# A change to a kernel

A Trainium2 kernel in raw Bass. Each change is traced through the code before it is run; then its result is given, and at the end why.

## The inputs

From the reference program:

~~~python
D_MODEL = 1024
BATCH = 1
SEQ = 512
DEPTH = 2
N_GROUPS = 4
GROUP_WIDTH = D_MODEL // N_GROUPS
D_MIX = N_GROUPS * GROUP_WIDTH
HEAD_DIM = 64
N_HEADS_G = GROUP_WIDTH // HEAD_DIM
RWKV_LORA = 32
RWKV_DECAY_SCALE = math.exp(-0.5)
RWKV_LNX_EPS = 64e-5
RWKV_IN = 3 * GROUP_WIDTH + 2 * RWKV_LORA
RWKV_COLS = RWKV_IN + GROUP_WIDTH
BRANCH_COLS = 4 * GROUP_WIDTH
W_IN_COLS = RWKV_COLS + 3 * BRANCH_COLS
CONV_WIDTH = 3
MOBA_BLOCK = 256
MOBA_TOPK = 3
MOBA_QBLOCK = 128
RET_CHUNK = 128
REL_BUCKETS = 32
REL_MAX_DIST = 128
NORM_EPS = 1e-6
kernel_name = "hymba_style_rwkv7_conv_moba_retnet_hybrid"
_drawn_inputs = setup_inputs
def setup_inputs(seed: int = 0) -> dict:
    key = jax.random.key(seed)
    ks = jax.random.split(key, 17)
    f32 = jnp.float32
    nrm = lambda k, shape: jax.random.normal(k, shape, f32)
    G, L = GROUP_WIDTH, RWKV_LORA
    return {
        "x": nrm(ks[0], (BATCH, SEQ, D_MODEL)),
        "norm_w": 1.0 + 0.02 * nrm(ks[1], (DEPTH, D_MODEL)),
        "w_in": nrm(ks[2], (DEPTH, D_MODEL, W_IN_COLS)) * D_MODEL ** -0.5,
        "w_out": nrm(ks[3], (DEPTH, D_MIX, D_MODEL)) * D_MIX ** -0.5,
        "rwkv_mu": jax.random.uniform(ks[4], (DEPTH, RWKV_IN), f32),
        "rwkv_w0": 0.5 * nrm(ks[5], (DEPTH, G)),
        "rwkv_w2": nrm(ks[6], (DEPTH, L, G)) * 0.5 * L ** -0.5,
        "rwkv_a0": 0.5 * nrm(ks[7], (DEPTH, G)),
        "rwkv_a2": nrm(ks[8], (DEPTH, L, G)) * 0.5 * L ** -0.5,
        "rwkv_k_k": 0.85 + 0.05 * nrm(ks[9], (DEPTH, G)),
        "rwkv_k_a": 1.0 + 0.05 * nrm(ks[10], (DEPTH, G)),
        "rwkv_r_k": 0.1 * nrm(ks[11], (DEPTH, N_HEADS_G, HEAD_DIM)),
        "rwkv_lnx_w": 1.0 + 0.02 * nrm(ks[12], (DEPTH, G)),
        "rwkv_lnx_b": 0.02 * nrm(ks[13], (DEPTH, G)),
        "conv_w": nrm(ks[14], (DEPTH, CONV_WIDTH, G)) * CONV_WIDTH ** -0.5,
        "rel_bias": 0.5 * nrm(ks[15], (REL_BUCKETS, N_HEADS_G)),
        "final_norm_w": 1.0 + 0.02 * nrm(ks[16], (D_MODEL,)),
    }
def setup_inputs(seed=0):
    import zlib
    import numpy as np
    out = dict(_drawn_inputs(seed))
    spreads = {}
    factors = {'rwkv_k_k': 8.0,
     'rwkv_lnx_w': 6.953,
     'rwkv_lnx_b': 6.882,
     'final_norm_w': 8.165,
     'rel_bias': 3.522}
    for name, (base, spread) in spreads.items():
        noise = np.random.default_rng([zlib.crc32(name.encode()), seed]).standard_normal(out[name].shape)
        drawn = base * np.exp(spread * noise) if base else spread * noise
        out[name] = __import__('jax').numpy.asarray(drawn.astype(out[name].dtype))
    for name, factor in factors.items():
        out[name] = (out[name] * factor).astype(out[name].dtype)
    return out
~~~

## The kernel

This version passes the check below. Parts that the changes do not touch are left out, as marked.

~~~python
import math
from contextlib import ExitStack
import numpy as np
import concourse.bass as bass
from concourse import mybir
F32 = mybir.dt.float32
F32R = mybir.dt.float32r
I32 = mybir.dt.int32
U8 = mybir.dt.uint8
ALU = mybir.AluOpType
ACT = mybir.ActivationFunctionType
AX_X = mybir.AxisListType.X
P = 128
DEPTH = 2
T = 512
D = 1024
G = 256
HEADS = 4
N = 64
NT = T // P
KT = D // P
# ... lines 22 to 32 left out
RAW, HI, LO = 2, 4, 4
# ... lines 34 to 42 left out
TILES = ["k0", "k1", "wa", "r0", "r1", "v0", "v1", "rwkv_g0", "rwkv_g1",
# ... lines 44 to 47 left out
OUT_SLOTS = [f"out{q}" for q in range(8)]
OUT_EARLY = (0, 1, 2, 4, 5, 6)
STREAM = TILES + OUT_SLOTS
# ... lines 51 to 68 left out
PARTS = ((0, 1), (2,), (3,))
# ... lines 70 to 76 left out
    out, at = [], 0
# ... lines 78 to 83 left out
def layer_steps():
# ... lines 85 to 93 left out
    last = [("copy", j) for j in ("mq0", "mq1", "mk0", "mk1", "mv0", "mv1")] + [("gate", "moba", 0), ("gate", "moba", 1)]
    last += [("conv_c", 0), ("conv_c", 1), ("conv_h", 0), ("conv_h", 1), ("conv_b", 0), ("conv_b", 1), ("gate", "conv", 0), ("gate", "conv", 1)]
    slots = 2 * len(last)
    mid, after = [[] for _ in range(slots)], [[] for _ in range(slots)]
# ... lines 98 to 139 left out
Y_ORDER = [6, 7, 4, 5, 0, 1, 2, 3]
# ... lines 141 to 145 left out
    layer = []
# ... lines 147 to 228 left out
def trunk_kernel(nc, x, norm_w, w_in, w_out, rwkv_mu, rwkv_w0, rwkv_w2, rwkv_a0, rwkv_a2, rwkv_k_k,
# ... lines 230 to 238 left out
        for name, bank, readers in names:
# ... lines 240 to 245 left out
        bank, nf, nr, readers = place[part, name]
# ... lines 247 to 250 left out
    with ExitStack() as ctx:
        def sb(name, shape, dt=F32):
            return ctx.enter_context(nc.sbuf_tensor(name, shape, dt))
        bank = [ctx.enter_context(nc.psum_tensor(f"bank{i}", [P, 512], F32)) for i in range(8)]
        XY = sb("x_or_y", [P, KT, T])
        act_hi = sb("act_hi", [P, KT, T], F32R)
        act_lo = sb("act_lo", [P, KT, T], F32R)
        w_raw = sb("w_raw", [P, RAW, KT, P])
        w_hi = sb("w_hi", [P, HI, KT, P], F32R)
        w_lo = sb("w_lo", [P, LO, KT, P], F32R)
        PG = 1040
        pages = sb("pages", [P, 25 * PG])
        cst = sb("constants", [P, N_CONST])
        lmask = sb("level_mask", [P, 2, len(LEVELS), CH], U8)
        bias = sb("bias", [P, HEADS, T])
# ... lines 266 to 272 stand in the diff
        stat_lo = sb("stat_lo", [P, 2, T], F32R)
        mean_r = sb("head_mean_r", [P, P], F32R)
        def page(i, n=1):
            return pages[:, i * PG:(i + n - 1) * PG + 1024]
        def pair(i):
            return page(i).rearrange("p (a t) -> p a t", a=2)
        def half(i, j):
            return pages[:, i * PG + 512 * j:i * PG + 512 * (j + 1)]
# ... lines 281 to 287 left out
        WA = page(10)[:, 0:T]
        WLOW, WSUM = half(10, 1)[0:2 * LORA], half(24, 1)[0:2 * LORA]
# ... lines 290 to 300 left out
        x_rows = XY[:].rearrange("p k t -> p (k t)").rearrange("p (t c) -> p t c", c=D)
        h_rows = lambda t, a: half(13 + t, a)
        norm_row = page(10)[0:1]
        first_pair = pages[:, 0:2 * D].rearrange("p (k r c) -> p k r c", k=KT, r=2)
        par_rows = page(24)[0:N_ROWS, 0:DEPTH * P].rearrange("r (l c) -> r l c", l=DEPTH)
        mask_words = page(11)[:, 0:2 * len(LEVELS) * CH].bitcast(I32)
        A_blk, T_blk, TT_blk, AT_prod = (page(6)[:, 256 * i:256 * (i + 1)].rearrange("p (i j) -> p i j", i=BLK) for i in range(4))
        zeros = pages[:, 9 * PG:10 * PG]
        eps_page = page(2)
# ... lines 310 to 316 stand in the diff
        Y1 = pair(24)
        CU = pages[:, 23 * PG:24 * PG].rearrange("p (a t) -> p a t", a=2)
        CA = pair(12)
        RST = half(24, 1)[:, 0:2 * 3 * N].rearrange("p (a c i) -> p a c i", a=2, c=NT - 1)
        LNS, RY, RSQ = pair(11), pair(8), pair(24)
        sem = {}
        def s(name):
            if name not in sem:
                sem[name] = ctx.enter_context(nc.semaphore(name))
            return sem[name]
        bank_full = [s(f"bank{i}_full") for i in range(8)]
        bank_read = [s(f"bank{i}_read") for i in range(8)]
        SIGNALS = {
            "root": NT, "rms": NT, "h_rows0": NT, "h_rows1": NT, "h_hi": 2 * NT, "out_used": len(OUT_EARLY),
            "sq_first": NT, "sq_base": 1, "sq_last": NT, "h_weighted": NT,
# ... lines 332 to 334 left out
            "ret_sq": 2, "ret_root": 2, "y_hi": KT, "y_split": KT, "y_conv": 2, "y_ret": 2, "y_rwkv": 2,
# ... lines 336 to 338 left out
        def at(name, layer, n=None):
            return s(name), layer * SIGNALS[name] + (SIGNALS[name] if n is None else n)
        def full(job, layer):
            b, nf, _, _ = locate(job, layer)
            return bank_full[b], nf + 1
        def read(job, layer, n=None):
            b, _, nr, readers = locate(job, layer)
            return bank_read[b], nr + (readers if n is None else n)
        def ps(job, layer):
            return bank[locate(job, layer)[0]]
        def done(job, layer):
            return bank_read[locate(job, layer)[0]]
# ... lines 351 to 367 left out
        def _(sp):
# ... lines 369 to 374 left out
            def load_weights(i):
                layer, j = divmod(i, n_stream)
                if i >= 2 + RAW:
                    sp.wait_ge(s("w_split"), i - RAW + 1)
# ... lines 379 to 443 left out
            def skew_bias():
# ... lines 445 to 448 left out
                load(bias[:, :, :], skewed[:, :, P - 1:P - 1 + T], "bias_back")
            i = 2 + RAW
            for layer in range(DEPTH):
                while i < (layer + 1) * n_stream:
                    j = i - layer * n_stream
                    if j == len(TILES) + 4:
                        sp.wait_ge(*full("moba_y1", layer))
                        weight = norm_w[layer + 1] if layer < DEPTH - 1 else final_norm_w
# ... lines 457 to 460 left out
                                sp.wait_ge(s("x_spill"), 16 * NT * layer)
                            load(x_rows[:, t, :], x_scratch[t] if layer > 0 else x[0, t * P:(t + 1) * P, :], f"x_back{t}")
                    if i == 9:
                        skew_bias()
                    if i == 12:
# ... lines 466 to 472 stand in the diff
                        for p in range(2):
                            sp.wait_ge(*read(f"bonus{p}", layer))
                        load(eps_page, ret_eps, "ret_eps")
                    load_weights(i)
                    i += 1
                if layer < DEPTH - 1:
                    for k in range(3):
                        load_weights(i)
                        i += 1
                    for t in range(NT):
# ... lines 483 to 489 stand in the diff
        @block.gpsimd
        def _(pool):
            pool.memset(par_rows, 0.0).then_inc(s("par_clear"), 1)
            pool.memset(zeros, 0.0).then_inc(s("zeros"), 1)
            H = KT // 2
            pool.wait_ge(s("const_a"), 16)
            n_stream = len(STREAM)
            for i in range(DEPTH * n_stream):
                if i >= HI:
                    before = divmod(i - HI, n_stream)
                    pool.wait_ge(*used(STREAM[before[1]], before[0]))
                lora = STREAM[i % n_stream] == "wa"
                n = 2 * LORA if lora else P
                for a in range(2):
                    k = slice(a * H, (a + 1) * H)
                    raw = raw_of(i, k, n)
                    if high_on_pool(i):
                        pool.wait_ge(*raw_in(i, a))
                        pool.tensor_tensor(w_hi[:, i % HI, k, 0:n], raw, const("one").unsqueeze(2).to_broadcast([P, H, n]), ALU.mult).then_inc(s("w_high_pool"), 1)
# ... lines 509 to 511 left out
                    low = w_hi[:, i % HI, k, n:2 * n] if lora else w_lo[:, i % LO, k, :]
                    ins = pool.tensor_tensor(low, raw, w_hi[:, i % HI, k, 0:n].bitcast(F32), ALU.subtract)
                ins.then_inc(s("w_split"), 1)
        @block.tensor
        def _(pe):
            mm = pe.matmul
# ... lines 518 to 522 left out
            def end(ins, job, layer):
                ins.then_inc(bank_full[locate(job, layer)[0]], 1)
            def turn(t, layer):
                for a in range(2):
                    pe.wait_ge(*at(f"h_rows{a}", layer, t + 1))
                    b = begin(f"h{t}{a}", layer - 1)
                    for j in range(NT):
                        ins = pe.transpose(b[:, j * P:(j + 1) * P], h_rows(t, a)[:, j * P:(j + 1) * P], ident)
                    end(ins, f"h{t}{a}", layer - 1)
            pe.wait_ge(s("const_a"), 16)
            pe.wait_ge(s("norm_loaded"), 16)
            for a in range(2):
                b = begin(f"nw{a}", -1)
                end(mm(b[:, :], const("one")[0:1, :].to_broadcast([1, P]), norm_row[:, a * T:(a + 1) * T], start=True, stop=True), f"nw{a}", -1)
# ... lines 537 to 543 stand in the diff
                def product(job, n):
                    i = layer * len(STREAM) + STREAM.index(job)
                    if n == 0:
                        pe.wait_ge(s("w_split"), i + 1)
                        begin(job, layer)
                    k = Y_ORDER[n] if job == LAST_TILE else n
                    b = ps(job, layer)
                    hi, lo = w_hi[:, i % HI, k, :], w_lo[:, i % LO, k, :]
                    mm(b[:, :], hi, act_hi[:, k, :], start=n == 0, stop=False)
                    if job != "wa":
                        mm(b[:, :], lo, act_hi[:, k, :], start=False, stop=False)
                    ins = mm(b[:, :], hi, act_lo[:, k, :], start=False, stop=n == KT - 1)
                    if job == LAST_TILE and n < KT - 1:
                        ins.then_inc(s("h_used"), 1)
                    if n == KT - 1:
                        end(ins, job, layer)
                def quarter(job, q):
                    in_quarters.add(job)
                    for n in range(q * KT // 4, (q + 1) * KT // 4):
                        product(job, n)
                def project(job):
                    if job not in in_quarters:
                        for n in range(KT):
                            product(job, n)
                def params():
                    pe.wait_ge(s("par_loaded"), 16 * 10)
                    for l in range(DEPTH):
                        b = begin(f"params{l}", -1)
                        end(pe.transpose(b[:, 0:N_ROWS], par_rows[:, l, :], ident[0:N_ROWS, 0:N_ROWS]), f"params{l}", -1)
                def k_part(job, first, ns):
                    i = layer * len(STREAM) + STREAM.index(job)
                    b = ps(job, layer)
                    cols = slice(first * P, (first + 2) * P)
                    for n in ns:
                        if first == 0 and n == 0:
                            pe.wait_ge(s("w_split"), i + 1)
# ... lines 580 to 583 left out
                        hi, lo = w_hi[:, i % HI, n, :], w_lo[:, i % LO, n, :]
# ... lines 585 to 698 left out
                def attend_scores(u):
# ... lines 700 to 704 left out
                    for qb, c0, w in unit_blocks(u):
                        last = qb == PARTS[u % len(PARTS)][-1]
# ... lines 707 to 839 left out
                def retain_values(p):
# ... lines 841 to 850 left out
                    for c in range(1, NT):
                        ts = slice(c * P, (c + 1) * P)
                        for hh in range(2):
                            hr = slice(64 * hh, 64 * hh + 64)
                            ins = mm(yb[hr, ts], RST[hr, p, c - 1, :], RQ[hr, p, ts], start=False, stop=c == NT - 1, skip_group_check=True)
                    end(ins, f"ret_y{p}", layer)
                def ln_var():
# ... lines 858 to 864 left out
                def out_rows(q, ts):
                    i = layer * len(STREAM) + len(TILES) + q
                    a, pair = divmod(q, 4)
                    hi, lo = (w[:, i % n].rearrange("p k c -> p (k c)") for w, n in ((w_hi, HI), (w_lo, LO)))
                    pe.wait_ge(s("w_split"), i + 1)
                    for j in range(2):
                        k = Y_ORDER[2 * pair + j]
                        wc = slice(j * T, (j + 1) * T)
                        if a == 0:
                            pe.wait_ge(*at("y_split", layer, 2 * pair + j + 1))
                        for t in ts:
                            tc = slice(t * P, (t + 1) * P)
                            first, last = pair == 0 and j == 0, pair == 3 and j == 1
                            b = begin(f"o{a}_{t}", layer) if first else ps(f"o{a}_{t}", layer)
                            mm(b[:, :], act_hi[:, k, tc], hi[:, wc], start=first, stop=False)
                            mm(b[:, :], act_hi[:, k, tc], lo[:, wc], start=False, stop=False)
                            ins = mm(b[:, :], act_lo[:, k, tc], hi[:, wc], start=False, stop=last)
                            if last:
                                end(ins, f"o{a}_{t}", layer)
                    return ins
                def out(q):
                    ins = out_rows(q, ROW_ORDER)
                    if q in OUT_EARLY:
                        ins.then_inc(s("out_used"), 1)
                def out_end():
                    for t in (0, 1):
                        for q in (5, 6, 7):
                            out_rows(q, [t])
                    if layer < DEPTH - 1:
                        turn(0, layer + 1)
                    out_rows(5, [2, 3]).then_inc(s("out_used"), 1)
                    out_rows(6, [2])
                    if layer < DEPTH - 1:
                        turn(1, layer + 1)
                    out_rows(7, [2])
                    out_rows(6, [3]).then_inc(s("out_used"), 1)
                    out_rows(7, [3])
                run = dict(k_pair=k_pair, quarter=quarter, shift=shift, copy=copy, gate=gate, conv_c=conv_c, conv_h=conv_h,
                           conv_b=conv_b, kk_square=kk_square, lora=lora, bonus=bonus, to_rows=to_rows, scores=scores,
                           inverse_x=inverse_x, inverse_y=inverse_y, inverse_yt=inverse_yt, attend_scores=attend_scores,
                           attend_turn=attend_turn, attend_values=attend_values, chunk_b=chunk_b, chunk_uw=chunk_uw, chunk_gh=chunk_gh, chunk_q=chunk_q, chunk_y1=chunk_y1,
                           chain=chain, chunk_y=chunk_y, retain_state=retain_state, retain_scores=retain_scores, retain_values=retain_values,
                           ln_var=ln_var, ret_stat=ret_stat, out=out, out_end=out_end)
                for name, *args in STEPS:
                    if name in run:
                        run[name](*args)
        @block.scalar
        def _(act):
            go = act.activation
            act.wait_ge(s("const_a"), 16)
            go(small[:, 24:25], const("eps")[:, 0:1], ACT.Sqrt)
            def high(t, layer):
                for a in range(2):
                    act.wait_ge(*full(f"h{t}{a}", layer - 1))
                    go(act_hi[:, a * NT:(a + 1) * NT, t * P:(t + 1) * P], ps(f"h{t}{a}", layer - 1)[:, :].rearrange("p (k c) -> p k c", c=P), ACT.Copy)\
                        .then_inc(s("h_hi"), 1)
            for two in (0, 2):
                for t in (two, two + 1):
                    act.wait_ge(s(f"x_loaded{t}"), 16)
                    go(page(12), page(17 + t), ACT.Square, scale=D ** -0.5, accum_out=mean_sq[:, t:t + 1]).then_inc(s("x_mean"), 1)
                    act.wait_ge(s("x_mean"), t + 1)
                    go(root[:, t:t + 1], mean_sq[:, t:t + 1], ACT.Sqrt, bias=const("eps")[:, 0:1]).then_inc(s("root"), 1)
                for t in (two, two + 1):
                    high(t, 0)
            for l in range(DEPTH):
                act.wait_ge(*full(f"params{l}", -1))
                go(par[:, l, :], ps(f"params{l}", -1)[:, 0:N_ROWS], ACT.Copy).then_inc(done(f"params{l}", -1), 1)
            def weight_high(job, layer):
                i = layer * len(STREAM) + STREAM.index(job) + HI
                if i >= DEPTH * len(STREAM) or high_on_pool(i):
# ... lines 935 to 938 left out
                for a in range(2):
                    k = slice(a * KT // 2, (a + 1) * KT // 2)
                    go(w_hi[:, i % HI, k, 0:n], w_raw[:, i % RAW, k, 0:n], ACT.Copy).then_inc(s("w_high"), 1)
            for layer in range(DEPTH):
                def shift(job):
# ... lines 944 to 949 left out
                    if job == "wa":
                        go(WLOW, ps(job, layer)[n:2 * n, :], ACT.Copy).then_inc(done(job, layer), 1)
                        act.wait_ge(*read(job, layer))
                        go(dst[0:n], WSUM, ACT.Identity, scale=der[0:n, layer, c:c + 1]).then_inc(s("wa_scaled"), 1)
                    else:
                        go(dst[0:n], ps(job, layer)[0:n, :], ACT.Identity, scale=der[0:n, layer, c:c + 1]).then_inc(done(job, layer), 1)
                    weight_high(job, layer)
                def kk_input():
                    for p in range(2):
# ... lines 959 to 961 left out
                        go(stat_hi[:, p, :], K[:, p, :], ACT.Square, scale=par[:, layer, KKP + p:KKP + p + 1]).then_inc(s("kk_high"), 1)
                        go(KN[:, p, :], K[:, p, :], ACT.Square, scale=par[:, layer, KKP + p:KKP + p + 1]).then_inc(s("kk_sq"), 1)
                def kk_norm():
                    for p in range(2):
                        act.wait_ge(*full(f"kk{p}", layer))
                        go(KN[:, p, :], ps(f"kk{p}", layer)[:, :], ACT.Sqrt, scale=64.0).then_inc(done(f"kk{p}", layer), 1)
# ... lines 968 to 970 left out
                def lora():
                    for p in range(2):
                        for z, dst, c in (("zw", TH, HW0), ("za", TA, HA0)):
                            act.wait_ge(*full(f"{z}{p}", layer))
                            go(dst[:, p, :], ps(f"{z}{p}", layer)[:, :], ACT.Tanh, scale=0.5, bias=der[:, layer, c + p:c + p + 1])\
                                .then_inc(done(f"{z}{p}", layer), 1)
                def decay_exp():
                    for p in range(2):
                        act.wait_ge(*at("decay_sum", layer, p + 1))
                        src = TH[:, p, :].rearrange("p (c t) -> p c t", t=CH)
                        go(Pd[:, p, :, 1:CH + 1], src, ACT.Exp, scale=-0.5 * DECAY).then_inc(s("decay_exp"), 1)
                        go(PI[:, p, :], TH[:, p, :], ACT.Exp, scale=0.5 * DECAY).then_inc(s("decay_exp"), 1)
                def factors(part):
                    for p in range(2) if part == 2 else ():
                        act.wait_ge(*full(f"kk{p}", layer))
                        act.wait_ge(*at("rkv", layer, p + 1))
                        go(stat_hi[:, p, :], R[:, p, :], ACT.Copy).then_inc(s("rkv_high"), 1)
                def gate(group, p):
# ... lines 989 to 993 left out
                    go(XY[:, k, :], ps(job, layer)[:, :], ACT.Tanh, scale=0.5).then_inc(done(job, layer), 1)
                    weight_high(job, layer)
                def copy(job):
# ... lines 997 to 1009 left out
                    go(dst, ps(job, layer)[:, :], ACT.Copy).then_inc(done(job, layer), 1)
                    weight_high(job, layer)
                def to_rows(what):
                    for p in range(2) if what != "rv" else ():
# ... lines 1014 to 1016 left out
                        if what == "alp":
# ... lines 1018 to 1020 left out
                            ins.then_inc(done(job, layer), 1)
                        else:
                            if what == "mv":
                                act.wait_ge(*read(f"ret_ms{1}", layer))
                            go(rows[what][:, :, p * P:(p + 1) * P], src.rearrange("p (t c) -> p t c", t=NT), ACT.Copy).then_inc(done(job, layer), 1)
                def inverse_x(n):
                    for g in range(2):
# ... lines 1028 to 1030 left out
                        go(Xm[:, g], ps(f"x{n}_{g}", layer)[:, :].rearrange("p (j c) -> p j c", j=2 * HEADS), ACT.Copy)\
                            .then_inc(done(f"x{n}_{g}", layer), 1)
                def attend_scores(u):
                    e = unit_first(u)
                    for hh in range(2):
                        for j, (qb, c0, w) in enumerate(unit_blocks(u)):
# ... lines 1037 to 1039 left out
                            go(pb, pb, ACT.Exp, bias=row_max[:, n:n + 1], accum_out=row_sum[:, n:n + 1]).then_inc(s("prob"), 1)
                def attend_turn(u):
                    w = sum(w for _, _, w in unit_blocks(u))
                    for hh in range(2):
                        act.wait_ge(*full(f"pt{u}_{hh}", layer))
                        go(PT[:, hh, 0:w], ps(f"pt{u}_{hh}", layer)[:, 0:w], ACT.Copy).then_inc(done(f"pt{u}_{hh}", layer), 1)
                def conv_b(p):
                    weight_high(f"cb{p}", layer)
                def conv_h(p):
# ... lines 1049 to 1051 left out
                    go(CA[:, p, :], CU[:, p, 0:T], ACT.Copy, scale=par[:, layer, CONVW + p:CONVW + p + 1]).then_inc(s("conv_tap"), 1)
                def conv_c(p):
# ... lines 1054 to 1056 left out
                    go(CU[:, p, 2:T + 2], ps(f"cc{p}", layer)[:, :], ACT.Copy).then_inc(done(f"cc{p}", layer), 1)
                    weight_high(f"cc{p}", layer)
                def chunk_b():
                    blocks = BA.rearrange("p (g o h) x i -> p o g h x i", o=2, h=HEADS)
                    for odd in range(2):
                        act.wait_ge(*full(f"b{odd}", layer))
                        go(blocks[:, odd, :, :, 0, :], ps(f"b{odd}", layer)[:, :].rearrange("p (g h c) -> p g h c", g=2, h=HEADS), ACT.Copy)\
                            .then_inc(done(f"b{odd}", layer), 1)
                def chunk_uw():
                    for t in range(NT):
                        act.wait_ge(*full(f"uw{t}", layer))
                        go(UW[:, t * HEADS:(t + 1) * HEADS, :, :],
                           ps(f"uw{t}", layer)[:, :].rearrange("p (m x i) -> p m x i", m=HEADS, x=2), ACT.Copy)\
                            .then_inc(done(f"uw{t}", layer), 1)
                def chunk_y1():
                    act.wait_ge(*at("y_ret", layer))
                    for c in range(2):
# ... lines 1074 to 1077 left out
                        ins.then_inc(done(f"y1{c}", layer), 1)
                def retain_state():
# ... lines 1080 to 1083 left out
                    go(RST, ps("ret_state", layer)[:, 0:2 * (NT - 1) * N].rearrange("p (a c i) -> p a c i", a=2, c=NT - 1), ACT.Copy)\
                        .then_inc(done("ret_state", layer), 1)
                def retain_out(p):
                    act.wait_ge(*full(f"ret_y{p}", layer))
                    act.wait_ge(*full(f"bonus{p}", layer))
                    go(stat_hi[:, p, :], ps(f"ret_y{p}", layer)[:, :], ACT.Square).then_inc(s("ret_high"), 1)
                    go(RSQ[:, p, :], ps(f"ret_y{p}", layer)[:, :], ACT.Square).then_inc(s("ret_sq"), 1)
                    go(RY[:, p, :], ps(f"ret_y{p}", layer)[:, :], ACT.Copy).then_inc(done(f"ret_y{p}", layer), 1)
                def ln_scale(p):
                    act.wait_ge(*at("ln_scaled", layer, p + 1))
                    go(Y1[:, p, :], Y1[:, p, :], ACT.Identity, scale=par[:, layer, LNW + p:LNW + p + 1], bias=par[:, layer, LNB + p:LNB + p + 1])\
                        .then_inc(s("ln_affine"), 1)
                def ln_square():
                    for p in range(2):
                        act.wait_ge(*read(f"y2{p}", layer))
                        act.wait_ge(*full(f"ret_ms{p}", layer))
                        go(stat_hi[:, p, :], Y1[:, p, :], ACT.Square).then_inc(s("ln_high"), 1)
                        go(LNS[:, p, :], Y1[:, p, :], ACT.Square).then_inc(s("ln_sq"), 1)
                def ln_var():
                    for p in range(2):
                        act.wait_ge(*full(f"var{p}", layer))
                        go(LNS[:, p, :], ps(f"var{p}", layer)[:, :], ACT.Sqrt, bias=const("eps")[:, 1:2]).then_inc(done(f"var{p}", layer), 1)
                def ret_root():
                    for p in range(2):
                        act.wait_ge(*read(f"ret_ms{p}", layer))
                        go(RSQ[:, p, :], RSQ[:, p, :], ACT.Sqrt).then_inc(s("ret_root"), 1)
                def split_y(k):
                    n = Y_ORDER.index(k)
                    if n < KT - 1:
                        act.wait_ge(s("h_used"), layer * (KT - 1) + n + 1)
                    else:
                        act.wait_ge(*full(LAST_TILE, layer))
                    if k // 2 == 2:
                        act.wait_ge(*read(f"moba_y{k % 2}", layer))
# ... lines 1118 to 1124 stand in the diff
                            act.wait_ge(*read(f"o0_{t}", layer))
                            go(half(21 + t // 2, t % 2), XY[:, 2 * t, :], ACT.Square, scale=D ** -0.5, accum_out=first_sq[:, t:t + 1]).then_inc(s("sq_first"), 1)
                        go(small[:, 24:25], const("eps")[:, 0:1], ACT.Sqrt)
                def row_norm(t):
                    act.wait_ge(*read(f"o1_{t}", layer))
                    go(half(23 + t // 2, t % 2), XY[:, 2 * t + 1, :], ACT.Square, scale=D ** -0.5, accum_out=mean_sq[:, t:t + 1]).then_inc(s("sq_last"), 1)
                    act.wait_ge(*at("sq_last", layer, t + 1))
                    act.wait_ge(*at("sq_base", layer))
                    go(root[:, t:t + 1], mean_sq[:, t:t + 1], ACT.Sqrt, bias=sq_base[:, t:t + 1]).then_inc(s("root"), 1)
# ... lines 1134 to 1139 stand in the diff
                        high(0, layer + 1)
                    row_norm(1)
                    weight_high("out5", layer)
# ... lines 1143 to 1149 stand in the diff
                    weight_high("out6", layer)
                    weight_high("out7", layer)
                run = dict(shift=shift, kk_input=kk_input, kk_norm=kk_norm, lora_tanh=lora_tanh, lora=lora, factors=factors,
# ... lines 1153 to 1159 stand in the diff
        @block.vector
        def _(dve):
            tt, ts, stt = dve.tensor_tensor, dve.tensor_scalar, dve.scalar_tensor_tensor
            n_step = [0]
            def mark(ins):
# ... lines 1165 to 1169 left out
            def invert_root(t, layer):
                dve.wait_ge(*at("root", layer, t + 1))
                dve.reciprocal(rms[:, t:t + 1], root[:, t:t + 1]).then_inc(s("rms"), 1)
                dve.wait_ge(*at("rms", layer, t + 1))
            def low(t, layer):
                for a in range(2):
                    dve.wait_ge(*at("h_hi", layer, 2 * t + a + 1))
                    place = (slice(None), slice(a * NT, (a + 1) * NT), slice(t * P, (t + 1) * P))
                    tt(act_lo[place], ps(f"h{t}{a}", layer - 1)[:, :].rearrange("p (k c) -> p k c", c=P), act_hi[place].bitcast(F32), ALU.subtract)\
                        .then_inc(done(f"h{t}{a}", layer - 1), 1)
            dve.memset(bias_rows[:, :, T:DIST], MASKED)
            for a in range(2):
                dve.wait_ge(*full(f"nw{a}", -1))
            for two in (0, 2):
                for t in (two, two + 1):
                    invert_root(t, 0)
                    for a in range(2):
                        stt(h_rows(t, a), half(17 + t, a), rms[:, t:t + 1], ps(f"nw{a}", -1)[:, :], ALU.mult, ALU.mult).then_inc(s(f"h_rows{a}"), 1)
# ... lines 1188 to 1195 left out
            for c, n, src, a, b in ((MUC, 7, MU, -1.0, 1.0), (HW0, 2, W0, 0.5, 0.0), (HA0, 2, A0, 0.5, 0.0),
                                    (KA2, 2, KAP, 0.5, 0.0), (KA1, 2, KAP, -0.5, 1.0)):
                ts(der[:, :, c:c + n], par[:, :, src:src + n], a, b, ALU.mult, ALU.add).then_inc(s("derived"), 1)
# ... lines 1199 to 1202 left out
            for layer in range(DEPTH):
                def pads():
                    dve.memset(Pd[:, :, :, 0:1], 1.0).then_inc(s("pads"), 1)
                def shift(job):
# ... lines 1207 to 1211 left out
                    if job == "wa":
                        tt(WSUM, b[0:n, :], WLOW, ALU.add).then_inc(done(job, layer), 1)
# ... lines 1214 to 1217 left out
                    stt(dst[0:n, 1:T], b[0:n, 0:T - 1], par[0:n, layer, c:c + 1], dst[0:n, 1:T], ALU.mult, ALU.add)\
                        .then_inc(done(job, layer), 1)
                def stat_low(what, square):
                    for p in range(2):
                        dve.wait_ge(*at(f"{what}_high", layer, p + 1))
                        dve.wait_ge(*at({"kk": "kk_sq", "rkv": "rkv", "ret": "ret_sq", "ln": "ln_sq"}[what], layer, p + 1))
                        tt(stat_lo[:, p, :], square[:, p, :], stat_hi[:, p, :].bitcast(F32), ALU.subtract).then_inc(s(f"{what}_split"), 1)
# ... lines 1225 to 1231 left out
                def decay_scan():
# ... lines 1233 to 1235 left out
                    for p in range(2):
                        dve.tensor_tensor_scan(TH[:, p, :], const("chunk_reset"), TH[:, p, :], 0.0, ALU.mult, ALU.add).then_inc(s("decay_sum"), 1)
                def factors(part):
                    flat = Pd.rearrange("p a c t -> p (a c) t")
                    chunks = lambda v: v.rearrange("p a (c t) -> p (a c) t", t=CH)
                    def placed(to, a, b, name):
                        to, a, b = (v.rearrange("p (b o x) t -> p b o x t", o=2, x=2) for v in (chunks(to), a, b))
                        tt(to[:, :, 0], a[:, :, 0], b[:, :, 0], ALU.mult).then_inc(s(name), 1)
                        for x in range(2):
                            tt(to[:, :, 1, 1 - x], a[:, :, 1, x], b[:, :, 1, x], ALU.mult).then_inc(s(name), 1)
# ... lines 1246 to 1254 left out
                    elif part == 1:
# ... lines 1256 to 1259 left out
                        tt(PI, K, PI, ALU.mult).then_inc(s("kappa"), 1)
# ... lines 1261 to 1271 left out
                def bonus():
                    for p in range(2):
                        dve.wait_ge(*full(f"bonus{p}", layer))
                        stt(R[:, p, :], ps(f"bonus{p}", layer)[:, :], 64.0, V[:, p, :], ALU.mult, ALU.mult).then_inc(done(f"bonus{p}", layer), 1)
                def gate(group, p):
# ... lines 1277 to 1279 left out
                    stt(XY[:, k, :], XY[:, k, :], 1.0, ps(job, layer)[:, :], ALU.add, ALU.mult).then_inc(done(job, layer), 1)
                def scores(t):
                    for p in range(2):
                        for hh in range(2):
                            job = f"scores{t}{p}{hh}"
                            dve.wait_ge(*full(job, layer))
                            tt(SC[:, slot(t, 2 * p + hh), :], ps(job, layer)[:, 0:256], const("score_mask"), ALU.mult).then_inc(done(job, layer), 1)
# ... lines 1287 to 1304 left out
                def inverse_y(n):
                    for g in range(2):
                        dve.wait_ge(*full(f"y{n}_{g}", layer))
                        dve.copy_predicated(Ti[:, g], mask(n, 0), ps(f"y{n}_{g}", layer)[:, :].rearrange("p (j c) -> p j c", j=2 * HEADS))\
                            .then_inc(done(f"y{n}_{g}", layer), 1)
                def inverse_yt(n):
                    for g in range(2):
                        dve.wait_ge(*full(f"yt{n}_{g}", layer))
                        dve.copy_predicated(TiT[:, g], mask(n, 1), ps(f"yt{n}_{g}", layer)[:, :].rearrange("p (j c) -> p j c", j=2 * HEADS))\
                            .then_inc(done(f"yt{n}_{g}", layer), 1)
                def rotate(job):
# ... lines 1316 to 1325 left out
                    tt(dst, dst, raw, ALU.add).then_inc(s("rotated"), 1)
                def attend_scores(u):
# ... lines 1328 to 1330 left out
                    for hh in range(2):
# ... lines 1332 to 1335 left out
                        ins.then_inc(done(job, layer), 1)
# ... lines 1337 to 1349 left out
                def attend_out(p):
                    dve.wait_ge(*full(f"moba_y{p}", layer))
                    finish_tile(4 + p, ps(f"moba_y{p}", layer)[:, :]).then_inc(done(f"moba_y{p}", layer), 1)
# ... lines 1353 to 1358 left out
                def conv_h(p):
                    dve.wait_ge(*full(f"ch{p}", layer))
                    dve.wait_ge(*read(f"cc{p}", layer))
                    tt(CU[:, p, 2:T + 2], CU[:, p, 2:T + 2], ps(f"ch{p}", layer)[:, :], ALU.mult).then_inc(done(f"ch{p}", layer), 1)
# ... lines 1363 to 1367 left out
                def conv_b(p):
                    dve.wait_ge(*full(f"cb{p}", layer))
                    tt(CA[:, p, :], CA[:, p, :], ps(f"cb{p}", layer)[:, :], ALU.mult).then_inc(done(f"cb{p}", layer), 1)
# ... lines 1371 to 1376 left out
                def chunk_gh():
                    we = w_end[:].rearrange("p a (t x) -> p a t x", x=2)
                    for c in range(2):
# ... lines 1380 to 1382 left out
                        ins.then_inc(done(f"g{c}", layer), 1)
                    for c in range(2):
# ... lines 1385 to 1387 left out
                        ins.then_inc(done(f"h{c}", layer), 1)
# ... lines 1389 to 1391 left out
                def chunk_q():
                    rho = AR[:, 1].rearrange("p a (b o x i) -> p a b o x i", o=2, x=2, i=CH)
                    for c in range(2):
# ... lines 1395 to 1399 left out
                        ins.then_inc(done(f"q{c}", layer), 1)
                def chain(c):
# ... lines 1402 to 1405 left out
                    ins.then_inc(done(f"chain{c}", layer), 1)
                def chunk_y():
                    for c in range(2):
                        dve.wait_ge(*read(f"y1{c}", layer))
                    for p in range(2):
                        dve.wait_ge(*full(f"y2{p}", layer))
                        tt(Y1[:, p, CH:T], Y1[:, p, CH:T], ps(f"y2{p}", layer)[:, CH:T], ALU.add).then_inc(done(f"y2{p}", layer), 1)
                def to_rows(what):
# ... lines 1414 to 1416 left out
                    for p in range(2):
                        dve.wait_ge(*full(f"rows_rv{p}", layer))
                        tt(rows["rv"][:, :, p * P:(p + 1) * P].rearrange("p t (h n) -> p t h n", h=2),
                           ps(f"rows_rv{p}", layer)[:, :].rearrange("p (t h n) -> p t h n", t=NT, h=2),
                           decay[:, :, 2 * p:2 * p + 2].unsqueeze(3).to_broadcast([P, NT, 2, N]), ALU.mult).then_inc(done(f"rows_rv{p}", layer), 1)
# ... lines 1422 to 1428 left out
                def retain_scores(p):
                    for hh in range(2):
                        job = f"rs{2 * p + hh}"
                        dve.wait_ge(*full(job, layer))
                        tt(RSB[:, hh, :].rearrange("p (c t) -> p c t", c=NT), ps(job, layer)[:, :].rearrange("p (c t) -> p c t", c=NT),
                           const("causal").unsqueeze(1).to_broadcast([P, NT, P]), ALU.mult).then_inc(done(job, layer), 1)
                def centre_v():
# ... lines 1436 to 1439 left out
                    stt(by_head, v_sum[:, :].unsqueeze(2).to_broadcast([P, MATS, N]), -1.0 / N, by_head, ALU.mult, ALU.add).then_inc(s("v_centred"), 1)
                def ret_stat():
                    dve.wait_ge(s("ret_eps"), 16 * (layer + 1))
                    for p in range(2):
                        dve.wait_ge(*full(f"ret_ms{p}", layer))
                        tt(RSQ[:, p, :], ps(f"ret_ms{p}", layer)[:, :], eps_page[:, p * T:(p + 1) * T], ALU.add).then_inc(done(f"ret_ms{p}", layer), 1)
                def ret_recip(i):
                    p, a = divmod(i, 2)
                    dve.wait_ge(*at("ret_root", layer, p + 1))
# ... lines 1449 to 1456 left out
                def ln_recip(i):
                    p, a = divmod(i, 2)
                    dve.wait_ge(*read(f"var{p}", layer))
                    v = LNS[:, p, a * T // 2:(a + 1) * T // 2]
                    mark(dve.reciprocal(v, v))
                def ln_scale(p):
                    dve.wait_ge(s("dve_step"), n_step[0])
                    y = Y1[:, p, :]
                    tt(y, y, LNS[:, p, :], ALU.mult).then_inc(s("ln_scaled"), 1)
                def rwkv_finish(p):
                    dve.wait_ge(*at("ln_affine", layer, p + 1))
                    link(tt(Y1[:, p, :], Y1[:, p, :], R[:, p, :], ALU.add))
                    finish_tile(p, Y1[:, p, :]).then_inc(s("y_rwkv"), 1)
                def split_y(k):
                    dve.wait_ge(*at("y_hi", layer, Y_ORDER.index(k) + 1))
                    tt(act_lo[:, k, :], XY[:, k, :], act_hi[:, k, :].bitcast(F32), ALU.subtract).then_inc(s("y_split"), 1)
                def add_out(a, t):
                    dve.wait_ge(*full(f"o{a}_{t}", layer))
                    dve.wait_ge(s(f"x_back{t}"), 16 * (layer + 1))
                    tt(XY[:, 2 * t + a, :], XY[:, 2 * t + a, :], ps(f"o{a}_{t}", layer)[:, :], ALU.add).then_inc(done(f"o{a}_{t}", layer), 1)
                def out(q):
                    if q != 3:
                        return
                    for t in ROW_ORDER:
                        add_out(0, t)
                    dve.wait_ge(s("next_loaded"), 16 * (layer + 1))
                    for t in ROW_ORDER:
                        dve.wait_ge(*read(f"o0_{t}", layer))
                        tt(h_rows(t, 0), XY[:, 2 * t, :], norm_next[:, 0:T], ALU.mult).then_inc(s("h_weighted"), 1)
                    dve.wait_ge(*at("sq_first", layer))
                    ts(sq_base, first_sq, NORM_EPS, None, ALU.add).then_inc(s("sq_base"), 1)
                def row_norm(t):
# ... lines 1489 to 1494 stand in the diff
                    row_norm(0)
                    add_out(1, 1)
                    if turned:
                        low(0, layer + 1)
                    row_norm(1)
                    add_out(1, 2)
# ... lines 1501 to 1507 stand in the diff
                        low(3, layer + 1)
                run = dict(shift=shift, kk_input=lambda: stat_low("kk", KN), ret_low=lambda: stat_low("ret", RSQ),
                           ln_square=lambda: stat_low("ln", LNS), kk_norm=kk_norm, decay_scan=decay_scan, factors=factors, bonus=bonus,
                           gate=gate, scores=scores, block_rows=block_rows, inverse_y=inverse_y, inverse_yt=inverse_yt, rotate=rotate,
                           attend_scores=attend_scores, attend_norm=attend_norm, attend_out=attend_out, conv_c=conv_c, conv_h=conv_h, conv_taps=conv_taps, conv_b=conv_b,
                           conv_out=conv_out, chunk_gh=chunk_gh, chunk_q=chunk_q, chain=chain, chunk_y=chunk_y,
                           to_rows=to_rows, retain_state=retain_state, retain_scores=retain_scores, centre_v=centre_v, ret_stat=ret_stat, ret_recip=ret_recip, ret_finish=ret_finish,
                           ln_recip=ln_recip, ln_scale=ln_scale, rwkv_finish=rwkv_finish, split_y=split_y,
                           out=out, out_end=out_end, decay_exp=pads)
# ... lines 1517 to 1519 left out
def shape_constants():
# ... lines 1521 to 1530 left out
    pos = np.arange(T)
# ... lines 1532 to 1576 left out
~~~

## The check

Each version is built for the chip and then run in the instruction-level simulator with its race detector on. The run must end, and the outputs must be finite and agree with the reference within bounds. A version can fail by a data race, a semaphore race, a deadlock, NaN or inf, wrong values, a read of memory that it has not written, or a refusal by the build. The simulator fills memory that was never written with NaN and refuses most reads of bytes that still belong to an earlier tile. The race detector takes semaphore waits and drains, with what follows from them, as order. Queue order serves between TensorE's matmuls and transposes, except in the row-tile case below; on another engine it does not order a compute instruction's write after an earlier compute instruction's read, whatever the distance. It also counts as data races, when nothing orders them, two engines on one PSUM bank and 32-partition quadrant, reads included; two matmuls from different row tiles of one tiling mode into one bank and quadrant; and two Pool instructions in which different Q7 cores both read or both write the same 16 partitions, the cores being counted from each operand's start partition. A wait on an engine's compute instruction covers its earlier compute instructions. Most reads of SBUF or PSUM bytes last written under another tensor's name are refused, padding included.

## Change 1, to the kernel above

~~~diff
--- before.py
+++ after.py
@@ -266,7 +266,7 @@
         par = sb("params", [P, DEPTH, N_ROWS])
         der = sb("params_derived", [P, DEPTH, N_DER])
         lora_w = sb("lora_w", [2 * LORA, DEPTH, G])
-        small = sb("small", [P, 36])
+        small = sb("small", [P, 38])
         w_end = sb("chunk_decay", [P, 2, NCH])
         v_sum = sb("v_sum", [P, MATS])
         stat_hi = sb("stat_hi", [P, 2, T], F32R)
@@ -310,7 +310,7 @@
         norm_next = page(2)
         row_sum, row_scale, row_max = small[:, 0:4], small[:, 4:8], small[:, 20:24]
         mean_sq, root, rms = small[:, 8:12], small[:, 12:16], small[:, 16:20]
-        first_sq, sq_base = small[:, 28:32], small[:, 32:36]
+        first_sq, sq_base, half_sq, last_base = small[:, 28:32], small[:, 32:36], small[:, 36:37], small[:, 37:38]
         UW = pages[:, 21 * PG:21 * PG + 2048].rearrange("p (m x i) -> p m x i", m=MATS, x=2)
         GT, HP, ST = (page(i).rearrange("p (a c i) -> p a c i", a=2, c=NCH) for i in (5, 3, 6))
         RSB, PB, PT = pair(1), pair(1), pair(10)
@@ -466,7 +466,7 @@
                         clear_inverses()
                     if j == TILES.index("mq1"):
                         blocks_out(layer)
-                    if j == TILES.index("mk1"):
+                    if j == TILES.index("mv0"):
                         inverses_back(layer)
                     if j == TILES.index("mq0"):
                         sp.wait_ge(*full("rows_v1", layer))
@@ -483,7 +483,7 @@
                         sp.wait_ge(*read(f"o1_{t}", layer))
                         load(x_scratch[t], x_rows[:, t, :], "x_spill")
             for t in range(NT):
-                for a in range(2):
+                for a in range(2) if t < NT - 1 else (1,):
                     sp.wait_ge(*at(f"h_rows{a}", DEPTH, t + 1))
                     sp.dma_start(out[0, t * P:(t + 1) * P, a * T:(a + 1) * T], h_rows(t, a)).then_inc(s("stored"), 16)
             sp.wait_ge(s("stored"), 16 * 2 * NT)
@@ -537,7 +537,7 @@
             turn(0, 0)
             turn(1, 0)
             b = begin("k0", 0)
-            for _ in range(14):
+            for _ in range(6):
                 mm(b[:, 0:P], ident, ident, start=True, stop=True)
             for layer in range(DEPTH):
                 in_quarters = set()
@@ -1118,7 +1118,7 @@
                     else:
                         act.wait_ge(*at({0: "y_rwkv", 1: "y_conv", 3: "y_ret"}[k // 2], layer, k % 2 + 1))
                     go(act_hi[:, k, :], XY[:, k, :], ACT.Copy).then_inc(s("y_hi"), 1)
-                def out(q):
+                def out_slot(q):
                     weight_high(f"out{q}", layer)
                     if q == 3:
                         for n, t in enumerate(ROW_ORDER):
@@ -1134,6 +1134,19 @@
                     act.wait_ge(*at("h_weighted", layer))
                     act.wait_ge(*at("rms", layer + 1, t + 1))
                     go(h_rows(t, 0), h_rows(t, 0), ACT.Copy, scale=rms[:, t:t + 1]).then_inc(s("h_rows0"), 1)
+                def last_row():
+                    t, cut = NT - 1, T // 2
+                    act.wait_ge(s("last_added"), 1)
+                    go(half(20, 0)[:, 0:cut], XY[:, 2 * t + 1, 0:cut], ACT.Square, scale=D ** -0.5, accum_out=half_sq).then_inc(s("sq_half"), 1)
+                    act.wait_ge(*read(f"o1_{t}", layer))
+                    go(half(20, 0)[:, cut:T], XY[:, 2 * t + 1, cut:T], ACT.Square, scale=D ** -0.5, accum_out=mean_sq[:, t:t + 1]).then_inc(s("sq_last"), 1)
+                    act.wait_ge(*at("sq_last", layer))
+                    act.wait_ge(s("last_base"), 1)
+                    go(root[:, t:t + 1], mean_sq[:, t:t + 1], ACT.Sqrt, bias=last_base).then_inc(s("root"), 1)
+                    act.wait_ge(*at("rms", layer + 1))
+                    go(h_rows(t, 0), h_rows(t, 0), ACT.Copy, scale=rms[:, t:t + 1]).then_inc(s("h_rows0"), 1)
+                    act.wait_ge(*at("h_rows0", DEPTH))
+                    act.dma_start(out[0, t * P:(t + 1) * P, 0:T], h_rows(t, 0)).then_inc(s("stored"), 16)
                 def out_end():
                     row_norm(0)
                     if layer < DEPTH - 1:
@@ -1143,7 +1156,10 @@
                     if layer < DEPTH - 1:
                         high(1, layer + 1)
                     row_norm(2)
-                    row_norm(3)
+                    if layer < DEPTH - 1:
+                        row_norm(3)
+                    else:
+                        last_row()
                     if layer < DEPTH - 1:
                         high(2, layer + 1)
                         high(3, layer + 1)
@@ -1153,7 +1169,7 @@
                            decay_exp=decay_exp, gate=gate, copy=copy, to_rows=to_rows,
                            inverse_x=inverse_x, attend_scores=attend_scores, attend_turn=attend_turn, conv_c=conv_c, conv_h=conv_h, conv_b=conv_b, chunk_b=chunk_b,
                            chunk_uw=chunk_uw, chunk_y1=chunk_y1, retain_state=retain_state, retain_out=retain_out,
-                           ln_square=ln_square, ln_scale=ln_scale, ln_var=ln_var, ret_root=ret_root, split_y=split_y, out=out, out_end=out_end)
+                           ln_square=ln_square, ln_scale=ln_scale, ln_var=ln_var, ret_root=ret_root, split_y=split_y, out=out_slot, out_end=out_end)
                 for name, *args in STEPS:
                     if name in run:
                         run[name](*args)
@@ -1489,6 +1505,15 @@
                     invert_root(t, layer + 1)
                     dve.wait_ge(*read(f"o1_{t}", layer))
                     stt(h_rows(t, 1), XY[:, 2 * t + 1, :], rms[:, t:t + 1], norm_next[:, T:2 * T], ALU.mult, ALU.mult).then_inc(s("h_rows1"), 1)
+                def add_last():
+                    row, b, cut = XY[:, KT - 1, :], ps("o1_3", layer), T // 2
+                    dve.wait_ge(*full("o1_3", layer))
+                    dve.wait_ge(s("x_back3"), 16 * (layer + 1))
+                    tt(row[:, 0:cut], row[:, 0:cut], b[:, 0:cut], ALU.add).then_inc(s("last_added"), 1)
+                    tt(row[:, cut:T], row[:, cut:T], b[:, cut:T], ALU.add).then_inc(done("o1_3", layer), 1)
+                    dve.wait_ge(s("sq_half"), 1)
+                    tt(last_base, half_sq, sq_base[:, 3:4], ALU.add).then_inc(s("last_base"), 1)
+                    dve.wait_ge(s("last_added"), 1)
                 def out_end():
                     turned = layer < DEPTH - 1
                     add_out(1, 0)
@@ -1501,7 +1526,10 @@
                     if turned:
                         low(1, layer + 1)
                     row_norm(2)
-                    add_out(1, 3)
+                    if turned:
+                        add_out(1, 3)
+                    else:
+                        add_last()
                     row_norm(3)
                     if turned:
                         low(2, layer + 1)
~~~

### Trace

**Step 1. Hunks in order.**
- `small` grows from 36 to 38 fp32 columns, 8 bytes per partition.
- New views: `half_sq` is column 36 and `last_base` is column 37 of `small`.
- `inverses_back(layer)` on SP moves from the `mk1` load to the `mv0` load.
- SP's final stores: t = 3 stores only a = 1. The wait on `stored` is unchanged.
- The warm-up matmuls into the bank of `k0` drop from 14 to 6.
- ACT's `out(q)` becomes `out_slot(q)`, and the run dict has `out=out_slot`.
- New ACT `last_row` uses page 20, `half_sq`, `mean_sq`, `root`, semaphores `last_added`, `sq_half`, `last_base`, and an ACT DMA on `stored`.
- ACT `out_end`: in the last layer `row_norm(3)` becomes `last_row()`.
- New DVE `add_last`, called in the last layer in place of `add_out(1, 3)`.

**Step 2. Views and name binding.** `small[:, 36:37]` and `[:, 37:38]` end at 38, inside `[P, 38]`. No other printed slice reaches past column 35. The total SBUF sum cannot be formed (N_CONST is left out) and growth is 8 bytes, so it is skipped.

`out[0, t * P:(t + 1) * P, 0:T]` in `last_row` must be the DRAM tensor. Would a local function named `out` capture it in the scalar block? The `def out(q)` there is now `def out_slot(q)`, so `out` is free and resolves in the enclosing kernel, the same binding SP's `sp.dma_start(out[0, ...` uses. The PE and DVE `out` functions are local to their own blocks. The STEPS key "out" still finds `out_slot`.

**Step 3. Counts on `stored`.** SP issues 2 + 2 + 2 + 1 = 7 DMAs and ACT issues 1, so 8 × 16 = 128. SP waits `16 * 2 * NT` = 128. Could different increments meet that wait? It asks for the whole total, so only all eight completions satisfy it. The Trainium skill's DMA page warns about waits below the total while two DMAs share a semaphore; no such intermediate wait is printed.

**Step 4. The DVE side, layer 1.** In `out_end`, `row_norm(2)` is followed by `add_last`. It waits `full("o1_3", 1)` and `x_back3` at 32, as `add_out` would.

First `tt` handles columns 0:256 and increments `last_added` to 1. Second `tt` handles 256:512 and increments the bank's read semaphore once, as `add_out` does, so `read("o1_3", 1)` is met after the second. The first read of the bank has no increment there, but no matmul into that bank follows in the last layer. Both reads are on DVE, and PE's write is behind the `full` wait, so no two engines meet on the bank.

Then `wait_ge(s("sq_half"), 1)` and `tt(last_base, half_sq, sq_base[:, 3:4], ...)`. `half_sq` was written by ACT with that increment. `sq_base` was written earlier by DVE itself in `out(3)`; DVE has no direct wait on it here. Does anything order this same-engine read after write? ACT's `row_norm(0)` waits `at("sq_base", layer)` before ACT issues the Square that raises `sq_half`, so DVE's wait on `sq_half` implies `sq_base` is complete. That chain holds. Operands are [P,1] SBUF starting at partition 0, legal for DVE.

Next, `row_norm(3)`'s `stt` reads all of `XY[:, 7, :]`. The first half is covered by `wait_ge(s("last_added"), 1)`, the second by `read("o1_3", 1)`.

**Step 5. The ACT side.** `last_row` waits `last_added` ≥ 1 before reading columns 0:256 of XY row 7, while DVE may be writing 256:512: disjoint bytes. For columns 256:512 it waits `read("o1_3")`. `half(20, 0)[:, 0:256]` and `[:, 256:512]` are disjoint outputs.

`at("sq_last", 1)` = 4 + 4 = 8: layer 0 gives 4, layer 1 rows 0..2 give 3, `last_row` gives 1. Met. `last_base` ≥ 1 comes from DVE after `sq_half`.

Root: sqrt(`mean_sq[3]` + `last_base`), with `last_base` = half sum + first-row mean square + NORM_EPS. All four pieces enter once, the three sums each at scale 1/D, provided `accum_out` overwrites, as `row_norm`'s use of the same form needs. Values agree with the old formula.

`row_norm`'s dropped waits: `sq_base` and `h_weighted` at full layer counts were already taken by ACT in rows 0..2, so program order on the queue retains them.

**Step 6. Cycle check.** Order: PE ends `o1_3`; DVE `last_added`; ACT `sq_half`; DVE `last_base`; ACT `root`. `root` reaches 4 × 3 = 12. DVE `invert_root(3, 2)` waits `at("root", 2, 4)` = 12 and raises `rms` to 12. ACT waits `at("rms", 2)` = 8 + 4 = 12. ACT's copy raises `h_rows0` to 12 (4 at start, 4 after layer 0, 4 here); `at("h_rows0", DEPTH)` = 8 + 4 = 12. Each wait's producer stands earlier on its own queue than any wait depending on it. The DMA then reads `h_rows(3, 0)` after the scaling write has completed, not merely issued. SP's a = 1 store waits `h_rows1` at 12, from `row_norm(3)` on DVE.

**Step 7. Page 20 as scratch.** The old row 3 used `half(24, 1)`; the new one uses `half(20, 0)`. The definitions that use page 20 in a layer are left out. Is any earlier reader unordered? ACT's write follows `last_added`, which DVE issues after `full("o1_3")`, so all earlier DVE and PE instructions are covered. ACT's own earlier accesses before `split_y` are covered because DVE waits `y_hi`. ACT's printed work after that uses pages 13 to 16 and 21 to 24. Pool, after its early `par_rows` and `zeros` clears, touches only weights and a constant. A DMA into page 20 whose consumer had not waited is not visible. `pages` is one tensor, so the name does not change. This closes as far as printed.

**Step 8. Reuse of `mean_sq[3]` and `root[3]` from layer 0.** ACT overwrites `mean_sq[:, 3:4]` after ACT's layer-0 Sqrt read it; `root` → DVE `rms` → later ACT waits order that. DVE's layer-0 reciprocal read of `root[3]` precedes the DVE instruction raising `last_base`.

**Step 9. The moved `inverses_back`.** Its body and TILES' middle are left out. Could SP now block before it? Moving from `mk1` to `mv0` puts `load_weights(mk1)` first, taking the order of the `last` list, with `mq0` at 9. That load, i = 12 in layer 0, waits `w_split` ≥ 11, so Pool must finish tile 10, needing `used` of tile 6 (`v1`). That is consumed in the shift stage, before the inverse work, so no cycle appears. The DMA only moves later on SP, and its consumers wait on something not printed; a later load delays them, and the loads of `mv0` onward still follow it.

**Step 10. Warm-up.** Six repeats of `mm(b[:, 0:P], ident, ident, start=True, stop=True)`; `k0`'s first product also has `start=True`, so nothing of them survives. No semaphore counts them.

**Step 11. Weighing.** No fault is found. The riskiest new access is DVE's `sq_base[:, 3:4]` read, closed by ACT's `act.wait_ge(*at("sq_base", layer))` in `row_norm` ahead of the `sq_half` increment. The first-half read in `row_norm(3)` is closed by `dve.wait_ge(s("last_added"), 1)`. The residual doubt is the unseen body of `inverses_back` and the unseen users of page 20. The forecast is a pass.

Verdict before the run: it passes the check (chance of passing: 86 in 100).

### Result

The version passed the check.

## Why change 1 passed

A near version failed with a data race:

~~~text
PsumBankConflict: PSUM bank conflict (core 0): DVE READ(bank3) and the earlier PE WRITE(bank3) both use PSUM bank 3, partitions 0-31, and nothing orders them: the earlier instruction is PE instruction #3648 and engine DVE is only synchronized with PE instructions through #3642.
Prior Instruction I-5103 :  PE Matmult out=[dt.float32@bank3_set+256:[[512, 128], [1, 256]]] in=[dt.float32r@w_hi_set+1792:[[4096, 128], [1, 256]], dt.float32r@act_lo_set+1920:[[4096, 128], [1, 128]]] start_tensor_calc=False stop_tensor_calc=True tile_size=(128, 128) tile_position=(0, 0)  update:S[bank3_full]++1
[cut]
~~~

From that version to this one:

~~~diff
--- before.py
+++ after.py
@@ -887,20 +887,4 @@
                     if q in OUT_EARLY:
                         ins.then_inc(s("out_used"), 1)
-                def last_halves():
-                    i = layer * len(STREAM) + len(TILES) + 7
-                    pe.wait_ge(s("w_split"), i + 1)
-                    b, tc = ps("o1_3", layer), slice(3 * P, T)
-                    for n in range(2):
-                        for j in range(2):
-                            k, last = Y_ORDER[6 + j], j == 1
-                            wc, oc = slice(j * T + n * T // 2, j * T + (n + 1) * T // 2), slice(n * T // 2, (n + 1) * T // 2)
-                            hi, lo = (w[:, i % r].rearrange("p k c -> p (k c)")[:, wc] for w, r in ((w_hi, HI), (w_lo, LO)))
-                            mm(b[:, oc], act_hi[:, k, tc], hi, start=False, stop=False, skip_group_check=True)
-                            mm(b[:, oc], act_hi[:, k, tc], lo, start=False, stop=False, skip_group_check=True)
-                            ins = mm(b[:, oc], act_lo[:, k, tc], hi, start=False, stop=last, skip_group_check=True)
-                        if n == 0:
-                            ins.then_inc(s("last_half"), 1)
-                        else:
-                            end(ins, "o1_3", layer)
                 def out_end():
                     for t in (0, 1):
@@ -915,8 +899,5 @@
                     out_rows(7, [2])
                     out_rows(6, [3]).then_inc(s("out_used"), 1)
-                    if layer < DEPTH - 1:
-                        out_rows(7, [3])
-                    else:
-                        last_halves()
+                    out_rows(7, [3])
                 run = dict(k_pair=k_pair, quarter=quarter, shift=shift, copy=copy, gate=gate, conv_c=conv_c, conv_h=conv_h,
                            conv_b=conv_b, kk_square=kk_square, lora=lora, bonus=bonus, to_rows=to_rows, scores=scores,
@@ -1527,8 +1508,7 @@
                 def add_last():
                     row, b, cut = XY[:, KT - 1, :], ps("o1_3", layer), T // 2
-                    dve.wait_ge(s("last_half"), 1)
+                    dve.wait_ge(*full("o1_3", layer))
                     dve.wait_ge(s("x_back3"), 16 * (layer + 1))
                     tt(row[:, 0:cut], row[:, 0:cut], b[:, 0:cut], ALU.add).then_inc(s("last_added"), 1)
-                    dve.wait_ge(*full("o1_3", layer))
                     tt(row[:, cut:T], row[:, cut:T], b[:, cut:T], ALU.add).then_inc(done("o1_3", layer), 1)
                     dve.wait_ge(s("sq_half"), 1)
~~~

The easiest place to break is `add_last`. It reads the last output row's PSUM bank in two pieces, so starting the first piece early is tempting. The printed version puts `dve.wait_ge(*full("o1_3", layer))` ahead of both `tt` instructions. The count waited for is reached only with `end` on the last matmul of `out_rows(7, [3])`, so PE has finished with the whole bank before DVE touches either half.

The near version split that product in `last_halves`. DVE waited only `last_half` before reading columns 0:256, and the `full` wait came between the two reads. The message names PE #3648, which writes at `bank3_set+256` and raises `bank3_full`: the closing matmul of the second half. DVE was ordered only through #3642, six matmuls earlier. Each half has 2 × 3 = 6 matmuls, so #3642 is the one that raised `last_half`. The DVE read is the first `tt`: the second stands behind the `full` wait, which #3648 raises.

The deciding rule is in the check and on the PSUM page: two engines on one bank and 32-partition quadrant conflict even at disjoint columns. The page calls this a hardware error.

After the PSUM reads, `last_added`, the bank's read count, `sq_half` and `last_base` order the SBUF steps.

The trace in hindsight. The forecast was right. Step 4 decided it: DVE waits `full` before both reads, and no later matmul enters that bank. It named the bank pairing correctly. Its final ranking put `sq_base[:, 3:4]` first as the riskiest access, while the near version broke on the bank read. Recounted: `stored` is 8 × 16 = 128; `root`, `rms` and `h_rows0` reach 12; `sq_last` reaches 8; a wait of 11 fits a load at i = 12. No printed line shows a step false, but none supports step 9's `mq0` at 9 and `mk1` at i = 12: `last` lists only the moba and conv tiles, and the retention tiles, absent from it, may stand before `mq0`. Step 7 rested on unprinted users of page 20, and step 9 on the unseen body of `inverses_back` and a guessed order of TILES. The pass settles both doubts for the simulator run only.

To carry over. When a PSUM result is evacuated in column halves to start earlier, check that the first read waits for the last matmul into that bank and quadrant, not merely for the matmuls that write its own columns, or that the later matmuls wait for that read.
